# A change to a kernel

A Trainium2 kernel in Tile. Each change is traced through the code before it is run; then its result is given, and at the end why.

## The inputs

From the reference program:

~~~python
D_MODEL = 2048
BATCH = 1
SEQ = 256
DEPTH = 2
DEC_BATCH = 8
DEC_SEQ = 1
PAST_LEN = 2048
PAGE_SIZE = 128
N_EVEN = (DEPTH + 1) // 2
N_ODD = DEPTH // 2
MIX_HALF = D_MODEL // 2
RET_HEADS = 4
RET_DK = MIX_HALF // RET_HEADS
RET_CHUNK = 128
HG_HEADS = 8
HG_DK = MIX_HALF // HG_HEADS
HG_DV = MIX_HALF // HG_HEADS
HG_CHUNK = 64
S5_GROUP = 16
S5_GROUPS = D_MODEL // S5_GROUP
S5_STATE = 64
D_FF = -(-8 * D_MODEL // (3 * 256)) * 256
ROPE_BASE = 10000.0
EPS = 1e-6
kernel_name = "retention_hgrn2_s5_hybrid_step"
~~~

The reference program's inputs, by name, type and shape:

~~~text
x_prompt: float32 [1, 256, 2048]
x_sample: float32 [8, 1, 2048]
state_ret: float32 [1, 8, 4, 256, 256]
state_hgrn: float32 [1, 8, 8, 128, 128]
state_s5_re: float32 [1, 8, 128, 64]
state_s5_im: float32 [1, 8, 128, 64]
attn_norm_g: float32 [1, 2048]
w_in: float32 [1, 2048, 8192]
ret_gn_g: float32 [1, 1024]
hg_lb: float32 [3, 1024]
hg_gn_g: float32 [1, 1024]
w_out: float32 [1, 2048, 2048]
ssm_norm_g: float32 [1, 2048]
s5_lam_re: float32 [1, 128, 64]
s5_lam_im: float32 [1, 128, 64]
s5_log_dt: float32 [1, 128]
s5_b_re: float32 [1, 128, 64, 16]
s5_b_im: float32 [1, 128, 64, 16]
s5_c_re: float32 [1, 128, 16, 64]
s5_c_im: float32 [1, 128, 16, 64]
s5_d: float32 [1, 2048]
w_glu_a: float32 [1, 2048, 2048]
w_glu_b: float32 [1, 2048, 2048]
ffn_norm_g: float32 [2, 2048]
w_ffn_gate: float32 [2, 2048, 5632]
w_ffn_up: float32 [2, 2048, 5632]
w_ffn_down: float32 [2, 5632, 2048]
final_norm_g: float32 [2048]
~~~

## The kernel

This version passes the check below. Parts that the changes do not touch are left out, as marked.

~~~python
from contextlib import ExitStack
import numpy as np
import concourse.bacc as bacc
import concourse.bass as bass
import concourse.tile as tile
from concourse import mybir
from concourse.bass_utils import run_bass_kernel_spmd
F32 = mybir.dt.float32
F32R = mybir.dt.float32r
AF = mybir.ActivationFunctionType
OP = mybir.AluOpType
D = 2048
KT = 16
NP = 256
NS = 8
T = NP + NS
DFF = 5632
FT = DFF // 128
RH = 4
HH = 8
EPS = 1e-6
CHUNKS = ((0, 16), (16, 32), (32, 44))
KPERM = [0, 1, 2, 3, 4, 5, 8, 9, 10, 11, 12, 13, 14, 15, 6, 7]
C_MASK, C_KDEC, C_W = 0, 7 * 64, 7 * 64 + 8
P_G0, P_GF0, P_G1, P_GF1, P_GFIN, P_RGN, P_HGN, P_LB, P_W = 0, 16, 32, 48, 64, 80, 88, 96, 120
class Block:
    def __init__(self, evac, tag="acc", bufs=2):
        self.evac, self.tag, self.bufs = evac, tag, bufs
        self.done = self.total = 0
        self.acc = None
class Unit:
    def __init__(self, blk, ap, rhs):
        self.blk, self.ap, self.rhs = blk, ap, rhs
        self.nk = len(rhs)
        blk.total += self.nk
class Step:
    def __init__(self, ctx, tc):
        self.tc, self.nc = tc, tc.nc
        pool = lambda name, **kw: ctx.enter_context(tc.tile_pool(name=name, bufs=1, **kw))
# ... lines 40 to 44 left out
        self.mx = None
        self.units, self.order, self.active = [], [], []
        self.nd = self.nsp = 0
        self.extra = 0
        self.relief = 0
        self.every = 0
        self.acts = None
        self.hold = None
    def plan(self, segs):
        for u, a, b in segs:
            if a == 0:
                u.idx = len(self.units)
                self.units.append(u)
            self.order.append((u, a, b))
    def plan_blocks(self, blocks):
        for us in blocks:
            self.plan([(u, 0, u.nk) for u in us])
    def load(self, i):
        u = self.units[i]
        u.raw = self.wp.tile([128, 8, 128], F32, name="raw", bufs=4)[:, :u.nk]
        self.nc.sync.dma_start(u.raw, u.ap)
    def split(self, i):
        u = self.units[i]
        u.hi = self.wp.tile([128, 8, 128], F32R, name="whi", bufs=4)[:, :u.nk]
        u.lo = self.wp.tile([128, 8, 128], F32R, name="wlo", bufs=4)[:, :u.nk]
        self.nc.scalar.activation(u.hi, u.raw, AF.Copy)
        e = self.nc.vector
        if self.relief > 0:
            self.relief -= 1
            e = self.nc.gpsimd
        elif self.every and i % self.every == 0:
            e = self.nc.gpsimd
        e.tensor_sub(u.lo, u.raw, u.hi.bitcast(F32))
    def ahead(self, i):
        low = min([i] + [e[0].idx for e in self.order[:4] if not callable(e)])
        n = min(len(self.units), low + 4)
        m = min(len(self.units), low + 8)
        while self.nsp < min(i + 4, n) or self.nd < min(i + 8, m):
            if self.nd < min(self.nsp + 4, m):
                self.load(self.nd)
                self.nd += 1
            else:
                self.split(self.nsp)
                self.nsp += 1
    def stream(self):
        mm = self.nc.tensor.matmul
        while self.order:
            u = self.order.pop(0)
            if callable(u):
                u()
                continue
            u, a, b = u
            self.ahead(u.idx)
            k = u.blk
            if k.acc is None:
                k.acc = self.ps.tile([128, 512], F32, name=k.tag, bufs=k.bufs)[:, :T]
            for j in range(a, b):
                while u.rhs[j]() is None:
                    self.extra += 1
                    self.slot()
# ... lines 105 to 109 left out
            if k.done == k.total:
                if self.hold is None:
                    k.evac(k.acc)
                else:
                    self.hold.append((k.evac, k.acc))
            self.slot()
    def slot(self):
        for g in list(self.active):
            if next(g, "end") == "end":
                self.active.remove(g)
    def drain(self):
        while self.active:
            self.slot()
    def phase(self):
        if self.mx is not None:
            self.mxs.close()
        self.mxs = ExitStack()
        self.mx = self.mxs.enter_context(self.tc.tile_pool(name=f"mx{len(self.units)}", bufs=1))
    def pt(self, tag="t", bufs=2):
        return self.ps.tile([128, 512], F32, name="p" + tag, bufs=bufs)
    def st(self, tag, bufs=1, w=T, dt=F32):
        return self.mx.tile([128, w], dt, name=tag, bufs=bufs)
    def act_set(self, name):
        if self.acts != name:
            self.nc.scalar.preload_act_table_set(name)
        self.acts = name
    def act(self, out, in_, func, **kw):
        if func in (AF.Ln, AF.Exp):
            self.act_set("natural_log_exp_and_others")
        else:
            self.acts = None
        self.nc.scalar.activation(out, in_, func, **kw)
    def rstd(self, out, sq, scale=1.0, w=T, tag=""):
        V = self.nc.vector
        t = self.st("lnt" + tag, 1)[:, :w]
        self.act(t, sq, AF.Ln, scale=scale, bias=self.eps)
        self.act(out, t, AF.Exp, scale=-0.5)
        yield
        V.scalar_tensor_tensor(t, out, -0.5 * scale, out, op0=OP.mult, op1=OP.mult)
        V.scalar_tensor_tensor(t, sq, EPS / scale, t, op0=OP.add, op1=OP.mult)
        yield
        V.scalar_tensor_tensor(out, t, 1.5, out, op0=OP.add, op1=OP.mult)
    def setup(self):
        per, nc = self.per, self.nc
        self.par = per.tile([128, P_W], F32, name="par")
        self.ident = per.tile([128, 128], F32, name="ident")
        self.xh = per.tile([128, KT, T], F32R, name="xh")
        self.xl = per.tile([128, KT, T], F32R, name="xl")
        self.a2h = per.tile([128, KT, T], F32R, name="a2h")
        self.a2l = per.tile([128, KT, T], F32R, name="a2l")
        self.R = per.tile([128, T], F32, name="R")
        self.onesD = per.tile([128, 128], F32, name="onesD")
        nc.vector.memset(self.onesD, 1.0 / D)
        self.eps = per.tile([128, 1], F32, name="eps")
        nc.vector.memset(self.eps, EPS)
        self.xmov = [(lambda kt=kt: (self.xh[:, kt], self.xl[:, kt])) for kt in range(KT)]
    def big(self):
        return self.per.tile([128, KT, T], F32, name="x")
    def operand(self, kt, g):
        gk = self.par[:, g + kt:g + kt + 1]
        self.nc.scalar.activation(self.xh[:, kt], self.x[:, kt], AF.Copy, scale=gk)
        self.nc.vector.scalar_tensor_tensor(self.xl[:, kt], self.x[:, kt], gk, self.xh[:, kt].bitcast(F32),
                                            op0=OP.mult, op1=OP.subtract)
    def square(self, kt, ss):
        if kt == 0:
            self.nc.scalar.activation(ss, self.x[:, kt], AF.Square)
        else:
            sq = self.st("sq", 2)
            self.nc.scalar.activation(sq, self.x[:, kt], AF.Square)
            self.nc.vector.tensor_add(ss, ss, sq)
    def token_rstd(self, ss):
        p = self.pt()
        self.nc.tensor.matmul(p[:, :T], self.onesD, ss, start=True, stop=True)
        yield from self.rstd(self.R, p[:, :T])
    def norm(self, ss):
        self.hold = []
        def run():
            yield from self.token_rstd(ss)
            held, self.hold = self.hold, None
            for f, acc in held:
                f(acc)
        self.active.append(run())
def layer0(S, I, O):
    nc, per, mx = S.nc, S.per, S.mx
    V, A, G, PE = nc.vector, nc.scalar, nc.gpsimd, nc.tensor
    big, operand, square, token_rstd, xmov = S.big, S.operand, S.square, S.token_rstd, S.xmov
    xh, xl, a2h, a2l, R, par, ident = S.xh, S.xl, S.a2h, S.a2l, S.R, S.par, S.ident
    S.x = x = big()
    cst = mx.tile([128, C_W], F32, name="cst")
    ones = {D: S.onesD}
    for n in (1, 256):
        ones[n] = mx.tile([128, 128], F32, name=f"ones{n}")
        V.memset(ones[n], 1.0 / n)
    warm = mx.tile([128, 1], F32, name="warm")
    V.memset(warm, 0.0)
    ready = set()
    amov = [(lambda kt=kt: (a2h[:, kt], a2l[:, kt]) if kt in ready else None) for kt in KPERM]
    cosR = mx.tile([128, T], F32, name="cosR")
    sinR = mx.tile([128, T], F32, name="sinR")
    lb = mx.tile([128, HH], F32, name="lb")
    lb1 = mx.tile([128, HH], F32, name="lb1")
    qz = mx.tile([128, 2, NS, 32], F32, name="qz")
    G.memset(qz, 0.0)
    def finish(kt, a, sg):
        V.tensor_mul(a, a, sg)
        A.activation(a2h[:, kt], a, AF.Copy)
        yield
        V.tensor_sub(a2l[:, kt], a, a2h[:, kt].bitcast(F32))
        ready.add(kt)
    def bcast_rows(v, n, name):
        d = S.dr.tile([128 * n, NS], F32, name=name + "d", bufs=2)
        for i in range(n):
            G.dma_start(d[128 * i:128 * i + 128], v[i][:, NP:T])
        vb = mx.tile([128, 2048], F32, name="vb", bufs=1)[:, :128 * n * NS].rearrange("p (v s) -> p v s", s=NS)
        G.dma_start(vb, bass.AP(tensor=d.tensor, offset=d.offset, ap=[[0, 128], [NS, 128 * n], [1, NS]]))
        return vb
    def qz_fill(t, q):
        for h in range(2):
            V.tensor_copy(qz[:, t, 4 * h:4 * h + 4, h:h + 1],
                          q[:, NP + 4 * h:NP + 4 * h + 4].rearrange("p (s o) -> p s o", o=1))
# ... lines 230 to 243 left out
    def ret_sample(h, H):
        st = {}
        def fetch(t, c):
            st[t, c] = mx.tile([128, 4, 256], F32, name="st", bufs=4)
            G.dma_start(st[t, c], I["sret"][h, t, :, 4 * c:4 * c + 4])
        fetch(0, 0)
        fetch(0, 1)
        while "v1" not in H:
            yield
        vb = bcast_rows([H["v0"], H["v1"]], 2, "vr")
        for _ in range(3):
            yield
        while "kr1" not in H:
            yield
        def update(t, c):
            k, stc = H[f"kr{t}"], st[t, c]
            if c == 0:
                V.tensor_scalar(k[:, NP:], k[:, NP:], 1.0 / 16, None, op0=OP.mult)
            A.activation(stc, stc, AF.Copy, scale=gammas[h])
            for g in range(4):
                s = 4 * c + g
                V.scalar_tensor_tensor(stc[:, g], vb[:, :, s], k[:, NP + s:NP + s + 1], stc[:, g],
                                       op0=OP.mult, op1=OP.add)
        def read(t, c):
            for g in range(4):
                PE.matmul(p[32 * g:32 * g + 32, :256], qz[:, t, 4 * c + g], st[t, c][:, g], start=t == 0 and c == 0,
                          stop=t == 1 and c == 1, tile_position=(0, 32 * g))
            G.dma_start(O["o_sret"][h, t, :, 4 * c:4 * c + 4], st[t, c])
        fetch(1, 0)
        fetch(1, 1)
        for i in range(4):
            update(i // 2, i % 2)
            yield
        while "qr1" not in H:
            yield
        for t in range(2):
# ... lines 280 to 359 left out
    def hg_sample(h, H):
        st = mx.tile([128, NS, 128], F32, name="st", bufs=4)
# ... lines 362 to 365 left out
        for _ in range(3):
# ... lines 367 to 385 left out
    score = [mx.tile([128, 2, 128], F32, name=f"score{i}") for i in range(2)]
# ... lines 387 to 390 left out
    def hg_head(h, H):
# ... lines 392 to 398 left out
        P = {0: f[:, :NP]}
        def decay(l):
            Pv = P[l - 1].rearrange("p (b t) -> p b t", t=2)
            bc = lambda t: Pv[:, :, t:t + 1].to_broadcast([128, NP >> l, 1 << (l - 1)])
            kv, qv = halves(k, l - 1), halves(q, l - 1)
            V.tensor_mul(kv[:, :, 0, :], kv[:, :, 0, :], bc(1))
            V.tensor_mul(qv[:, :, 1, :], qv[:, :, 1, :], bc(0))
            off = NP - (NP >> (l - 1))
            P[l] = pw[:, off:off + (NP >> l)]
            V.tensor_mul(P[l], Pv[:, :, 0], Pv[:, :, 1])
# ... lines 409 to 476 left out
    def in_block(b, evac):
        blk = Block(evac)
        return [Unit(blk, I["w_in"][b, :, 8 * i:8 * i + 8, :], xmov[8 * i:8 * i + 8]) for i in range(2)]
    def rot_first(H, n):
        def f(acc):
            H[n + "c"], H[n + "s"] = H["big"][:, 0], H["big"][:, 1]
            V.tensor_mul(H[n + "c"], acc, cosR)
            V.tensor_mul(H[n + "s"], acc, sinR)
        return f
    def rot_second(H, n):
        def f(acc):
            u1, u2 = H["big"][:, 2], H["big"][:, 3]
            V.tensor_mul(u1, acc, sinR)
            V.tensor_mul(u2, acc, cosR)
            i = 4 if n == "q" else 6
            r0, r1 = H["big"][:, i], H["big"][:, i + 1]
            V.tensor_sub(r0, H[n + "c"], u1)
            V.tensor_add(r1, H[n + "s"], u2)
            H[n + "r0"], H[n + "r1"] = r0, r1
        return f
    def place(H, tag):
        if tag == 8:
            H["big"] = big()
        return H["big"][:, tag] if isinstance(tag, int) else S.st(tag, 2)
    def plain(H, n, tag):
        def f(acc):
            H[n] = place(H, tag)
            V.tensor_mul(H[n], acc, R)
        return f
    def silu(H, n, tag):
        def f(acc):
            t = S.st("pre", 1)
            V.tensor_mul(t, acc, R)
            H[n] = place(H, tag)
            S.act(H[n], t, AF.Silu)
        return f
    def forget(H, h):
        def f(acc):
            t = S.st("pre", 1)
            V.tensor_mul(t, acc, R)
            S.act(t, t, AF.Sigmoid)
            H["f"], H["k"] = S.st("hf", 2), S.st("hk", 2)
            V.tensor_scalar(H["f"], t, lb1[:, h:h + 1], lb[:, h:h + 1], op0=OP.mult, op1=OP.add)
            V.tensor_scalar(H["k"], H["f"], -1.0, 1.0, op0=OP.mult, op1=OP.add)
        return f
    heads, samples = [], []
    def ret_blocks(h):
        H = {}
        heads.append((ret_head, h, H))
        samples.append(ret_sample(h, H))
        return [in_block(16 + 2 * h, plain(H, "v0", 8)), in_block(17 + 2 * h, plain(H, "v1", 9)),
                in_block(8 + 2 * h, rot_first(H, "k")), in_block(9 + 2 * h, rot_second(H, "k")),
                in_block(2 * h, rot_first(H, "q")), in_block(2 * h + 1, rot_second(H, "q")),
                in_block(24 + 2 * h, silu(H, "g0", 10)), in_block(25 + 2 * h, silu(H, "g1", 11))]
    def hg_blocks(h):
        H = {}
        heads.append((hg_head, h, H))
        samples.append(hg_sample(h, H))
        return [in_block(48 + h, plain(H, "v", "hv")), in_block(40 + h, forget(H, h)),
                in_block(32 + h, silu(H, "q", "hq")), in_block(56 + h, silu(H, "g", "hg"))]
# ... lines 537 to 542 left out
    S.plan([(b[0], 0, 8) for b in blocks[:4]] + [(b[1], 0, 8) for b in blocks[:4]])
    S.plan_blocks(blocks[4:])
    SY = nc.sync
    u0 = S.units[0]
    u0.raw = S.wp.tile([128, 8, 128], F32, name="raw", bufs=4)
    u0.hi = S.wp.tile([128, 8, 128], F32R, name="whi", bufs=4)
    u0.lo = S.wp.tile([128, 8, 128], F32R, name="wlo", bufs=4)
# ... lines 550 to 563 left out
    S.nd = 4
    A.activation(warm, warm, AF.Copy)
    for kt in range(0, 8, 2):
# ... lines 567 to 570 left out
    vb = mx.tile([128, 2048], F32, name="vb", bufs=1)
    sp = [vb[:, 2 * T * i:2 * T * i + 2 * T] for i in range(3)]
    def squares(n):
        t = sp[n and 1 + n % 2]
        A.activation(t, x[:, 2 * n:2 * n + 2].rearrange("p a n -> p (a n)"), AF.Square)
        if n:
            G.tensor_add(sp[0], sp[0], t)
# ... lines 578 to 583 left out
    S.nsp = 4
# ... lines 585 to 588 left out
    S.hold = []
# ... lines 590 to 605 left out
        held, S.hold = S.hold, None
        for f, acc in held:
            f(acc)
    def lower_bounds():
        e = mx.tile([128, 4, HH], F32, name="lbe")
# ... lines 611 to 613 left out
        for r in range(3):
            V.tensor_sub(e[:, r], lbv[:, r], e[:, 3])
        S.act(e[:, :3], e[:, :3], AF.Exp)
        V.tensor_add(e[:, 3], e[:, 0], e[:, 1])
        V.tensor_add(e[:, 3], e[:, 3], e[:, 2])
        V.reciprocal(e[:, 3], e[:, 3])
        V.tensor_mul(lb, e[:, 0], e[:, 3])
        V.tensor_scalar(lb1, lb, -1.0, 1.0, op0=OP.mult, op1=OP.add)
    S.active.append(first_norm())
    xin = {}
    def fetch_x(nt):
        if nt < KT:
            xin[nt] = S.st("hv", 2)
            G.dma_start(xin[nt], I["xT"][:, nt])
    state = {"samp": True}
    def mixers():
# ... lines 630 to 632 left out
        for _ in range(4):
            yield
        while todo or mains or tails or samp or samples:
            if samp is None and samples:
                samp = samples.pop(0)
            if samp is not None and next(samp, "end") == "end":
                samp = None
            state["samp"] = samp is not None or samples
            for key in list(tails):
                if next(tails[key], "end") == "end":
                    del tails[key]
            if mains:
# ... lines 645 to 650 left out
                else:
                    mains.append((key, g))
            if not mains and todo:
                fn, h, H = todo[0]
                if ("qr1" if fn is ret_head else "q") in H:
# ... lines 656 to 658 left out
                    next(mains[0][1])
                    mains.append(mains.pop(0))
                    if not todo:
                        fetch_x(0)
                        fetch_x(1)
            yield
    S.every = 8
    S.active.append(mixers())
    def out_first(nt, g, ss):
        def f(acc):
            if nt == 0:
                S.x = big()
            V.tensor_add(S.x[:, nt], xin.pop(nt), acc)
            fetch_x(nt + 2)
            if nt == KT - 1:
                operand(nt, g)
                square(nt, ss)
            else:
                S.active.append(next_operand(nt, g, ss))
        return f
    def next_operand(nt, g, ss):
        yield
        operand(nt, g)
        square(nt, ss)
    ss1 = per.tile([128, T], F32, name="ssx", bufs=2)
# ... lines 684 to 688 left out
    def sampled():
        while state["samp"]:
            S.slot()
    for i, b in enumerate(ob[:6]):
        if i == 5:
            S.order.append(sampled)
        S.plan([(b[0], 0, 8)])
        if i in (0, 1, 2, 3):
            S.order.append(S.slot)
    S.plan([(b[1], i, j) for i, j in ((0, 4), (4, 6), (6, 8)) for b in ob[:4]])
    S.plan([(b[1], 0, 8) for b in ob[4:6]])
# ... lines 700 to 703 left out
MAGIC = 12582912.0
def cmul(V, o, a, b, t):
    V.tensor_mul(t[0], a[0], b[0])
    V.tensor_mul(t[1], a[1], b[1])
    yield
    V.tensor_sub(o[0], t[0], t[1])
    V.tensor_mul(t[0], a[0], b[1])
    yield
    V.tensor_mul(t[1], a[1], b[0])
    V.tensor_add(o[1], t[0], t[1])
    yield
def s5_tables(S, I):
    nc = S.nc
    V, A, G, PE = nc.vector, nc.scalar, nc.gpsimd, nc.tensor
    outer, inner = ExitStack(), ExitStack()
    mo = outer.enter_context(S.tc.tile_pool(name="s5o", bufs=1))
    mp = [inner.enter_context(S.tc.tile_pool(name="s5i", bufs=1))]
    new = lambda name, shape, bufs=1, dt=F32: mp[0].tile(shape, dt, name=name, bufs=bufs)
    keep = lambda name, shape: mo.tile(shape, F32, name=name)
    col = lambda name: new(name, [128, 64])
    prm = new("prm", [128, 3, 64])
    G.dma_start(prm, I["s5p"])
    dg, dcol = keep("dg", [128, 2, KT]), keep("dcol", [128, KT])
    G.dma_start(dg, I["s5dk"])
    G.tensor_mul(dcol, dg[:, 0], dg[:, 1])
    mask16 = keep("mask16", [128, 16])
    G.dma_start(mask16, I["mask16"])
    lr, li, ld = prm[:, 0], prm[:, 1], prm[:, 2]
    S.every = 3
    ts, tt, stt = V.tensor_scalar, V.tensor_tensor, V.scalar_tensor_tensor
    yield
    def vexp(x, e, em1):
        xc, k, r, p, s2 = (col(f"e{i}") for i in range(5))
        ts(xc, x, -87.0, 88.0, op0=OP.max, op1=OP.min)
        ts(k, xc, 1.4426950408889634, None, op0=OP.mult)
        ts(k, k, MAGIC, None, op0=OP.add)
        ts(k, k, -MAGIC, None, op0=OP.add)
        stt(r, k, -LN2H, xc, op0=OP.mult, op1=OP.add)
        stt(r, k, -LN2L, r, op0=OP.mult, op1=OP.add)
        yield
        ts(p, r, 1.0 / 40320, None, op0=OP.mult)
        for i in (5040, 720, 120, 24, 6, 2, 1):
            stt(p, p, 1.0 / i, r, op0=OP.add, op1=OP.mult)
            if i == 120:
                yield
        yield
        ts(k, k, 127.0, 8388608.0, op0=OP.add, op1=OP.mult)
        ki = new("ki", [128, 64], 1, mybir.dt.int32)
        V.tensor_copy(ki, k)
        s2 = ki.bitcast(F32)
        V.tensor_mul(p, p, s2)
        if e is not None:
            V.tensor_add(e, p, s2)
        if em1 is not None:
            ts(k, s2, -1.0, None, op0=OP.add)
            V.tensor_add(em1, p, k)
        yield
# ... lines 761 to 784 left out
    def double(s, cm):
        stt(p, cm, 1.0, s, op0=OP.add, op1=OP.mult)
        stt(cm, s, -2.0, s, op0=OP.mult, op1=OP.mult)
        ts(s, p, 2.0, None, op0=OP.mult)
# ... lines 789 to 793 left out
    G.memset(pw[:, 1, :, 0:1], 0.0)
    one = lambda v: v.rearrange("p (n o) -> p n o", o=1)
    ar, ai, am1 = col("ar"), col("ai"), col("am1")
    V.tensor_mul(am1, E, cm)
# ... lines 798 to 826 left out
    for _ in range(3):
# ... lines 828 to 845 left out
    mp[0] = inner.enter_context(S.tc.tile_pool(name="s5k", bufs=1))
    def rotations():
# ... lines 848 to 851 left out
        n = 1
        while n < 32:
            ts(cc, cm, 1.0, None, op0=OP.add)
            V.tensor_mul(p, cc, cc)
# ... lines 856 to 867 left out
            else:
                w = min(n, 8)
                for off in range(0, n, w):
                    t = [new(f"rt{i}", [128, 64, 8])[:, :, :w] for i in range(2)]
                    bc = lambda v: one(v).to_broadcast([128, 64, w])
                    yield from cmul(V, [rot[:, i, :, n + off:n + off + w] for i in range(2)],
                                    [rot[:, i, :, off:off + w] for i in range(2)], (bc(cc), bc(s)), t)
# ... lines 875 to 884 left out
    for i in range(2):
        G.memset(bz[i], 0.0)
        G.memset(kp[i], 0.0)
    S.wb, S.wc, S.bn = [], [], []
    exp4 = lambda v, n: v.rearrange("p q (o c) -> p q o c", o=1).to_broadcast([128, 4, n, 16])
    pow4 = lambda v, n: v.rearrange("p q (e o) -> p q e o", o=1).to_broadcast([128, 4, n, 16])
    def coefs(kt):
        bc = new("bc", [128, 5, 4, 16], 2)
        G.dma_start(bc, I["s5t"][kt])
        return bc
    def through(kt, Tt, W):
# ... lines 896 to 898 left out
        for q in range(4):
            for i in range(2):
                PE.matmul(p[32 * q:32 * q + 32, :128], Bz[:, i, q].rearrange("p r c -> p (r c)"),
                          Tt[:, i, q, :8].rearrange("p e c -> p (e c)"), start=i == 0, stop=i == 1,
                          tile_position=(0, 32 * q))
        A.activation(Kp[:, 112:], p[:, :128], AF.Copy)
# ... lines 905 to 908 left out
        d = S.dr.tile([128, 8, 256], F32, name=f"wb{kt}", bufs=1)
        S.wb.append(d)
        w = new("wbt", [128, 1024])
        wv = w.rearrange("p (q r i s) -> p i q r s", q=4, r=2, i=2)
        for i in range(2):
            p = S.pt()
            for q in range(4):
                PE.transpose(p[:, 128 * q:128 * q + 128], W[:, i, q].rearrange("p j c -> p (j c)"), S.ident)
            A.activation(wv[:, i], p.rearrange("p (q r s) -> p q r s", q=4, r=2), AF.Copy)
            yield
        for j in range(8):
            G.dma_start(d[16 * j:16 * j + 16, :, 128:].rearrange("c g x -> g c x"),
                        Kp[:, 16 * (7 - j):16 * (7 - j) + 128])
        G.dma_start(d[:, :, :128], w.rearrange("p (g x) -> p g x", g=8))
        if kt % 4 == 0:
            S.bn.append(S.dr.tile([128, 4, 128], F32, name=f"bn{kt // 4}", bufs=1))
        for q in range(4):
            G.dma_start(S.bn[-1][32 * q:32 * q + 32, kt % 4].rearrange("(c r) x -> c r x", r=2),
                        w[112:, 256 * q:256 * q + 256].rearrange("c (r x) -> c r x", r=2))
    S.every = 4
    pend = []
    def tick(turn=False):
        for g in list(pend):
            if next(g, "end") == "end":
                pend.remove(g)
        if turn:
            next(turns, None)
    for kt in range(KT):
# ... lines 937 to 947 left out
        for _ in cmul(G, [bb[:, i] for i in range(2)], [bc[:, i] for i in range(2)], c2, tm):
# ... lines 949 to 951 left out
        C, P = [exp4(bc[:, 2 + i], 9) for i in range(2)], [pow4(pw[:, i, q4], 9) for i in range(2)]
        Tt = new("T", [128, 2, 4, 9, 16], 2)
        scratch = lambda n: [new(f"t{i}", [128, 4, 9, 16])[:, :, :n] for i in range(2)]
        t = scratch(9)
        V.tensor_mul(t[0], C[0], P[0])
# ... lines 957 to 960 left out
        yield
        V.tensor_add(Tt[:, 0], t[0], t[1])
        tick()
        yield
# ... lines 965 to 970 left out
        yield
        V.tensor_sub(Tt[:, 1], t[0], t[1])
        tick()
        yield
        Bz = bz[kt % 2]
        for h in range(2):
            A.activation(Bz[64 * h:64 * h + 64, :, :, h], bb[64 * h:64 * h + 64], AF.Copy)
        d = S.dr.tile([128, 2, 4, 128], F32, name=f"wc{kt}", bufs=1)
        G.dma_start(d, Tt[:, :, :, 1:9].rearrange("p r q e c -> p r q (e c)"))
        S.wc.append(d)
        tick(True)
        yield
        W = new("W", [128, 2, 4, 8, 16])
        B, P = [exp4(bb[:, i], 8) for i in range(2)], [pow4(fall[:, i, q4], 8) for i in range(2)]
        t = scratch(8)
# ... lines 986 to 997 left out
        yield
        pend.append(through(kt, Tt, W))
    while pend:
        tick(True)
        yield
    S.k0 = S.dr.tile([128, KT, 16], F32, name="k0d", bufs=1)
    G.dma_start(S.k0, k0)
    for _ in turns:
        yield
    inner.close()
    inner = ExitStack()
    mp[0] = inner.enter_context(S.tc.tile_pool(name="s5h", bufs=1))
    cts = {}
    def fetch_ct(kt):
        if kt < KT:
            cts[kt] = new("ct", [128, 4, 128], 2)
            G.dma_start(cts[kt], I["s5c"][:, kt:kt + 4])
    fetch_ct(0)
    pa = S.pt()
    PE.transpose(pa[:64, :128], rar, S.ident)
    PE.transpose(pa[:64, 128:256], rai, S.ident)
    at = new("at", [64, 256])
    A.activation(at, pa[:64, :256], AF.Copy)
    ad = S.dr.tile([2, 4, 2, KT, 64], F32, name="ad", bufs=1)
    for r in range(2):
        for h in range(2):
            G.dma_start(ad[r, :, h].rearrange("q k x -> k q x"), at[:, 128 * r + 64 * h:128 * r + 64 * h + 64])
    yield
    S.ah = S.dr.tile([64, KT, 2, 64], F32, name="ah", bufs=1)
    py = S.pt("o", 1)
    mask2 = new("mask2", [128, 2])
    G.dma_start(mask2, I["mask2"])
    for h in range(2):
        a8 = new("a8", [64, 2, 8, 64])
        for r in range(2):
            G.dma_start(a8[:, r], bass.AP(tensor=ad.tensor, offset=ad.offset + 8192 * r + 512 * h,
                                          ap=[[1024, 8], [0, 8], [1, 512]]))
        h0 = new("h0", [64, 2, 8, 64])
        G.dma_start(h0, I["s5h"][:, :, 8 * h:8 * h + 8])
        for _ in range(3):
            yield
        t = [new(f"rt{i}", [64, 8, 64]) for i in range(2)]
        ah = new("ah", [64, 8, 2, 64])
        yield from cmul(V, [ah[:, :, r] for r in range(2)], [a8[:, r] for r in range(2)],
                        [h0[:, r] for r in range(2)], t)
        G.dma_start(S.ah[:, 8 * h:8 * h + 8], ah)
        yield
        for b in range(2):
            kt = 8 * h + 4 * b
            ct = cts.pop(kt)
            fetch_ct(kt + 4)
            A.activation(ct[64:], ct[64:], AF.Copy, scale=-1.0)
            yield
            pa = S.pt()
            for k in range(4):
                PE.transpose(pa[:, 64 * k:64 * k + 64], ah[:, 4 * b + k].rearrange("p r s -> p (r s)"), S.ident[:64, :64])
            hT = new("hT", [128, 256])
            A.activation(hT, pa[:, :256], AF.Copy)
            yield
            for k in range(4):
                o = 16 * (kt + k)
                for q in range(4):
                    PE.matmul(py[32 * q:32 * q + 32, o:o + 16], ct[:, k, 32 * q:32 * q + 32],
                              hT[:, 64 * k + 16 * q:64 * k + 16 * q + 16], start=True, stop=True,
                              tile_position=(0, 32 * q))
# ... lines 1063 to 1069 left out
    S.tables = True
def s5(S, I, O, ss, zready):
    nc, per, wp = S.nc, S.per, S.wp
    V, A, G, PE, SY = nc.vector, nc.scalar, nc.gpsimd, nc.tensor, nc.sync
    while not S.tables:
        yield
    pool = ExitStack()
    mp = pool.enter_context(S.tc.tile_pool(name="s5m", bufs=1))
    new = lambda name, shape, bufs=1: mp.tile(shape, F32, name=name, bufs=bufs)
    flat = lambda v: v.rearrange("p a b -> p (a b)")
    wcs = [new(f"wcs{i}", [128, 1024]) for i in range(8)]
    WB = {}
    ring = lambda name, dt: wp.tile([128, 8, 128], dt, name=name, bufs=4)
    def load_wb(kt, hs=(0, 1)):
        for h in hs:
# ... lines 1085 to 1094 left out
            else:
                o = {(1, 1): 12, (10, 0): 12, (10, 1): 0, (11, 0): 0, (11, 1): 4, (12, 0): 4, (12, 1): 8, (13, 0): 8, (13, 1): 12}[kt, h]
                t = flat((S.a2h, S.a2l)[h][:, o:o + 4].bitcast(F32))[:, :1024]
            WB[kt, h] = t.rearrange("p (g x) -> p g x", g=4)
            SY.dma_start(WB[kt, h], S.wb[kt][:, 4 * h:4 * h + 4])
    def load_wc(kt):
        if kt < KT:
            SY.dma_start(wcs[kt % 8], S.wc[kt].rearrange("p i q x -> p (i q x)"))
    for _ in range(4):
        yield
    for kt in range(2, 6):
# ... lines 1106 to 1120 left out
    for kt in range(KT):
# ... lines 1122 to 1125 left out
    fin = new("fin", [128, 2, 64])
    while S.X is None:
        yield
    for kt in range(2):
# ... lines 1130 to 1134 left out
    yield
    while S.nd < len(S.units):
        yield
    for kt in range(6, 8):
        load_wb(kt)
    while S.nsp < len(S.units):
        yield
    for kt in range(8, 10):
# ... lines 1143 to 1159 left out
    for _ in S.rstd(rj, ms, w=40):
        pass
    S.act_set("gelu_apprx_tanh_and_others")
    U, X = S.U, S.X
    Hb = [X[:, 1056 * i:1056 * i + 1056].rearrange("p (r a n) -> p r a n", r=2, a=16) for i in range(2)]
    tm = X[:, 3136:4160].rearrange("p (r x) -> p r x", r=2)
    def scale(e, a, b):
        u = U[:, a:b].rearrange("p k r (q n) -> p (k r q) n", q=4)
        e.tensor_mul(u, u, rj[:, :32].rearrange("p (o n) -> p o n", o=1).to_broadcast([128, 8 * (b - a), 32]))
# ... lines 1169 to 1176 left out
    def products(kb, ks=range(4)):
        for k in ks:
            p = S.pt()
            v = p.rearrange("p (b r x) -> p b r x", b=4, r=2)
            for r in range(2):
                for q in range(4):
                    PE.matmul(v[32 * q:32 * q + 32, :, r], U[:, 4 * kb + k, r, 32 * q:32 * q + 32],
                              WB[4 * kb + k, q // 2][:, 2 * (q % 2) + r].rearrange("p (b x) -> p b x", b=4),
                              start=r == 0, stop=True, tile_position=(0, 32 * q), skip_group_check=True)
            if k % 2 == 0:
                sB[kb, k // 2] = flat(ring("wlo", F32R).bitcast(F32))
            A.activation(sB[kb, k // 2][:, 512 * (k % 2):512 * (k % 2) + 512], p, AF.Copy)
    def to_states(kb, ks=range(4)):
        if 0 in ks:
            pT[kb] = [S.pt("a", 2) for _ in range(2)]
        for k in ks:
            for i in range(2):
                o = 512 * (k % 2) + 128 * i
                PE.transpose(pT[kb][i][:, 128 * k:128 * k + 128], sB[kb, k // 2][:, o:o + 128], S.ident)
    def inject(kb):
        pc[kb] = [S.pt("o", 1), S.pt("s", 1)]
        for r in range(2):
            for i in range(2):
                o = pc[kb][r][:, 256 * i:256 * i + 256].rearrange("p (k b x) -> p k b x", k=2, b=2)
                v = sB[kb, i].rearrange("p (k b r x) -> p k b r x", k=2, b=4, r=2)[:, :, 2:, r]
                if kb == 0:
                    PE.matmul(o, S.ident, v, start=i == 0, stop=True, skip_group_check=True)
                else:
                    A.activation(o, v, AF.Copy)
    mags = {}
    def multipliers(kb):
        mags[kb] = new("magx", [128, 16, 32])
        A.activation(mags[kb], S.mag8[:, 16 * kb:16 * kb + 16].rearrange("p (a o) -> p a o", o=1).to_broadcast([128, 16, 32]),
                     AF.Copy)
        G.memset(mags[kb][:, :, 0:1], 0.0)
    H = {}
    def turn(kb, a=0, b=512):
        if a == 0:
            H[kb, "w"] = [S.ps.tile([128, 512], F32, name="acc", bufs=2) if kb < 3 else S.pt() for _ in range(2)]
        c, s = (flat(S.rot[:, i, 16 * kb:16 * kb + 16])[:, a:b] for i in range(2))
        p = [v[:, a:b] for v in pT[kb]]
        w0, w1, t0, t1 = [v[:, a:b] for v in H[kb, "w"]] + [tm[:, i, a:b] for i in range(2)]
        V.tensor_mul(w0, p[0], c)
        V.tensor_mul(t0, p[1], s)
        V.tensor_mul(w1, p[1], c)
        V.tensor_mul(t1, p[0], s)
        V.tensor_add(w0, w0, t0)
        V.tensor_sub(w1, w1, t1)
# ... lines 1225 to 1240 left out
    def outputs(kb):
        for k in range(4):
            W = wcs[(4 * kb + k) % 8].rearrange("p (i q x) -> p i q x", i=2, q=4)
# ... lines 1244 to 1255 left out
    def activate(kb):
        for i in range(2):
            zs[kb, i] = new("zs", [128, 512], 2)
            for r in range(2):
                A.activation(zs[kb, i].rearrange("p (y r) -> p r y", r=2)[:, r], pc[kb][r][:, 256 * i:256 * i + 256],
                             AF.Gelu_apprx_tanh)
    def features(kb):
        for i in range(2):
            zt = new("zt", [128, 512], 2)
            V.transpose(zt, zs[kb, i])
            for k in range(2):
                kt = 4 * kb + 2 * i + k
                v = lambda t: t[:, kt, :NP].rearrange("p (n j) -> p j n", j=8)
                src = zt[:, 256 * k:256 * k + 256].rearrange("p (j n) -> p j n", j=8)
                A.activation(v(S.a2h), src, AF.Copy)
                (G if kb < 3 else V).tensor_sub(v(S.a2l), src, v(S.a2h).bitcast(F32))
    def sample():
        p = S.pt()
        for kt in range(KT):
# ... lines 1275 to 1291 left out
        A.activation(ys, ys, AF.Gelu_apprx_tanh)
        v = lambda t: t[:, :, NP:]
        A.activation(v(S.a2h), ys, AF.Copy)
        yield
        V.tensor_sub(v(S.a2l), ys, v(S.a2h).bitcast(F32))
    smp = sample()
    more = lambda: next(smp, None)
    multipliers(0)
    products(0, (0, 1, 2))
# ... lines 1301 to 1306 left out
    for kt in range(4):
# ... lines 1308 to 1343 left out
    for _ in range(2):
# ... lines 1345 to 1360 left out
def sample_states(S, I, O):
    nc = S.nc
    flat = lambda v: v.rearrange("p a b -> p (a b)")
    pool = ExitStack()
    mp = pool.enter_context(S.tc.tile_pool(name="s5s", bufs=1))
    mask8 = mp.tile([128, 8], F32, name="mask8")
    nc.sync.dma_start(mask8, I["mask8"])
    for kb in range(4):
        ah, bn = mp.tile([64, 4, 128], F32, name="ah"), mp.tile([128, 4, 128], F32, name="bn")
        nc.sync.dma_start(ah, S.ah[:, 4 * kb:4 * kb + 4].rearrange("p k r s -> p k (r s)"))
        nc.sync.dma_start(bn, S.bn[kb])
        um = mp.tile([128, 4, 8, NS], F32, name="um")
        nc.gpsimd.tensor_mul(um, mask8.rearrange("p (a g o) -> p a g o", a=1, o=1).to_broadcast([128, 4, 8, NS]),
                             S.us[:, 4 * kb:4 * kb + 4].rearrange("p k (o s) -> p k o s", o=1).to_broadcast(
                                 [128, 4, 8, NS]))
        for _ in range(4):
            yield
        p = S.pt()
        for k in range(4):
            nc.tensor.matmul(p[:64, 128 * k:128 * k + 128], flat(um[:, k]), bn[:, k], start=True, stop=True)
        nc.vector.tensor_add(flat(ah), flat(ah), p[:64])
        nc.sync.dma_start(O["o_s5s"][:, 4 * kb:4 * kb + 4], ah)
        yield
    pool.close()
def out_block(ap, mov, ev, n=2):
    blk = Block(ev)
    w = len(mov) // n
    return [Unit(blk, ap[:, w * i:w * i + w], mov[w * i:w * i + w]) for i in range(n)]
def ffn(S, I, layer, after):
    V, A = S.nc.vector, S.nc.scalar
    R = S.R
    hmov = [(lambda k=k: (S.a2h[:, k], S.a2l[:, k])) for k in range(KT)]
    def gate(H):
        def f(acc):
            t, H["s"] = S.st("pre", 2), S.st("sg", 2)
            V.tensor_mul(t, acc, R)
            S.act(H["s"], t, AF.Silu)
        return f
    def up(H, k):
        def f(acc):
            t = S.st("up", 2)
            V.tensor_mul(t, acc, R)
            V.tensor_mul(t, t, H["s"])
            A.activation(S.a2h[:, k], t, AF.Copy)
            V.tensor_sub(S.a2l[:, k], t, S.a2h[:, k].bitcast(F32))
        return f
    def down(nt, last):
        def f(acc):
            V.tensor_add(S.x[:, nt], S.x[:, nt], acc)
            if last:
                after(nt)
        return f
    blocks = []
    for a, b in CHUNKS:
        for k in range(a, b):
            H = {}
            blocks += [out_block(I["w_gu"][layer, k, 0], S.xmov, gate(H)),
                       out_block(I["w_gu"][layer, k, 1], S.xmov, up(H, k - a))]
        for nt in range(KT):
            blocks.append(out_block(I["w_dn"][layer, nt, :, a:b], hmov[:b - a], down(nt, b == FT)))
    S.plan_blocks(blocks)
def glu(S, I, zready, after):
    V, A = S.nc.vector, S.nc.scalar
    zmov = [(lambda k=k: (S.a2h[:, k], S.a2l[:, k]) if k in zready else None) for k in range(KT)]
    def lin(H):
        def f(acc):
            H["a"] = S.st("pre", 2)
            A.activation(H["a"], acc, AF.Copy)
        return f
    def sig(H, nt):
        def f(acc):
            t = S.st("sg", 2)
            S.act(t, acc, AF.Sigmoid)
            V.tensor_mul(t, t, H["a"])
            V.tensor_add(S.x[:, nt], S.x[:, nt], t)
            after(nt)
        return f
    pairs = []
    for nt in range(KT):
        H = {}
        pairs.append([out_block(I["w_glu"][nt, 0], zmov, lin(H)), out_block(I["w_glu"][nt, 1], zmov, sig(H, nt))])
    first = pairs[0] + pairs[1]
    for b in pairs[1]:
        b[0].blk.tag = "pa"
    S.plan([(b[0], 0, 8) for b in first] + [(b[1], 0, 4) for b in first] + [(b[1], 4, 8) for b in first])
    for p in pairs[2:]:
        S.plan_blocks(p)
def build(ctx, tc, I, O):
    S = Step(ctx, tc)
# ... lines 1450 to 1452 left out
    ssx = lambda: S.per.tile([128, T], F32, name="ssx", bufs=2)
    def into_norm(g, ss):
        def after(nt):
            S.operand(nt, g)
            S.square(nt, ss)
        return after
    zready = set()
    S.tables, S.X = False, None
    ss = layer0(S, I, O)
    ss1 = []
    def into_ffn0():
        S.drain()
        S.phase()
        S.mag8 = S.mx.tile([128, 64], F32, name="mag8")
        S.rot = S.mx.tile([128, 2, 64, 32], F32, name="rot")
        S.y0 = S.mx.tile([128, KT, NS], F32, name="y0")
        S.us = S.mx.tile([128, KT, NS], F32, name="us")
        ss1.append(ssx())
        S.norm(ss)
        S.active.append(early())
    gen = s5(S, I, O, ss1, zready)
    def early():
        yield from s5_tables(S, I)
        for v in gen:
            if v == "last":
                return
            yield
    def rows(nt):
        if nt == 0:
            S.act_set("natural_log_exp_and_others")
            S.U = S.per.tile([128, KT, T], F32, name="xh").rearrange("p a b -> p (a b)")[:, :4096].rearrange(
                "p (k r n) -> p k r n", k=KT, r=2)
            S.X = S.per.tile([128, KT, T], F32, name="xl").rearrange("p a b -> p (a b)")
        t = S.X[:, 2112 + 256 * (nt % 4):2112 + 256 * (nt % 4) + 256]
        nc.vector.transpose(t.rearrange("p (j c) -> p j c", j=8), S.x[:, nt, :NP].rearrange("p (n j) -> p j n", j=8))
        yield
        yield
        p = S.pt()
        for r in range(2):
            nc.tensor.transpose(p[:, 128 * r:128 * r + 128], t[:, r::2], S.ident)
        nc.scalar.activation(S.U[:, nt].rearrange("p r n -> p (r n)"), p[:, :256], AF.Copy)
    def after_ffn0(nt):
        if nt < KT - 1:
            S.square(nt, ss1[0])
        else:
            S.last = S.st("sq", 2)
            nc.scalar.activation(S.last, S.x[:, nt], AF.Square)
        g = rows(nt)
        next(g)
        S.active.append(g)
    S.order.append(into_ffn0)
    ffn(S, I, 0, after_ffn0)
    S.stream()
    S.drain()
    S.wide = S.units[-1].lo
    ss2 = ssx()
    def after_glu(nt):
        if nt == 0:
            S.xh = S.per.tile([128, KT, T], F32R, name="xh")
            S.xl = S.per.tile([128, KT, T], F32R, name="xl")
        S.operand(nt, P_GF1)
        S.square(nt, ss2)
    ss3, y = [], []
    def into_ffn1():
        ss3.append(ssx())
        S.norm(ss2)
        S.active.append(sample_states(S, I, O))
    def after_all(nt):
        if nt == KT - 3:
            S.act_set("natural_log_exp_and_others")
        if nt == 0:
            y.append(S.per.tile([128, KT, T], F32, name="xh"))
        if nt < KT - 1:
            S.square(nt, ss3[0])
        else:
            S.last = S.st("sq", 2)
            nc.scalar.activation(S.last, S.x[:, nt], AF.Square)
        nc.scalar.activation(y[0][:, nt], S.x[:, nt], AF.Copy, scale=S.par[:, P_GFIN + nt:P_GFIN + nt + 1])
    glu(S, I, zready, after_glu)
    for v in gen:
        if v == "glu":
            break
    S.active.append(gen)
    S.order.append(into_ffn1)
    ffn(S, I, 1, after_all)
    S.stream()
# ... lines 1539 to 1541 left out
    for _ in S.rstd(S.R, p[:, :T]):
        pass
    y = y[0]
    for a, b, e in ((0, 1, nc.vector), (1, 2, nc.vector), (2, 4, nc.vector), (4, 6, nc.gpsimd), (6, 8, nc.vector),
                    (8, 10, nc.vector), (10, 12, nc.gpsimd), (12, 14, nc.vector), (14, 16, nc.vector)):
        e.tensor_mul(y[:, a:b], y[:, a:b], S.R.rearrange("p (o n) -> p o n", o=1).to_broadcast([128, b - a, T]))
        nc.sync.dma_start(O["o_y"][:, a:b], y[:, a:b])
    S.mxs.close()
def host(inputs):
    f = lambda n: np.asarray(inputs[n])
    A = {}
    perm = np.arange(D).reshape(64, 2, 16).transpose(0, 2, 1).reshape(-1)
# ... lines 1554 to 1556 left out
    def wblk(w, k, n):
        return np.ascontiguousarray(w.reshape(k, 128, n, 128).transpose(2, 1, 0, 3))
    A["w_in"] = wblk(f("w_in")[0][perm], KT, 64)
    A["w_out"] = wblk(f("w_out")[0].reshape(KT, 128, D)[KPERM].reshape(D, D)[:, perm], KT, KT)
    col = lambda v: v.reshape(-1, 128).T
    A["par"] = np.ascontiguousarray(np.concatenate(
        [col(f("attn_norm_g")[0][perm]), col(f("ffn_norm_g")[0][perm]), col(f("ssm_norm_g")[0][perm]), col(f("ffn_norm_g")[1][perm]),
# ... lines 1564 to 1587 left out
    A["w_glu"] = np.stack([wblk(f("w_glu_a")[0][perm][:, perm], KT, KT), wblk(f("w_glu_b")[0][perm][:, perm], KT, KT)], 1)
    pair = lambda v: np.moveaxis(v.reshape(64, 2, 64, *v.shape[2:]), 0, 2).reshape(128, 64, *v.shape[2:])
    ld = np.broadcast_to(f("s5_log_dt")[0][:, None], (128, 64))
    A["s5p"] = np.ascontiguousarray(np.stack([pair(v) for v in (f("s5_lam_re")[0], f("s5_lam_im")[0], ld)], 1))
# ... lines 1592 to 1598 left out
    A["s5c"] = np.ascontiguousarray(np.stack(cT).reshape(2, KT, 4, 2, 64, 16).transpose(0, 4, 1, 2, 5, 3).reshape(128, KT, 128))
    h0 = np.stack([f("state_s5_re")[0], f("state_s5_im")[0]]).reshape(2, NS, KT, 8, 64)
    A["s5h"] = np.ascontiguousarray(h0.transpose(3, 1, 0, 2, 4).reshape(64, 2, KT, 64))
    A["mask16"] = (t[:, None] % 16 == np.arange(16)).astype(np.float32)
    A["mask2"] = (t[:, None] % 2 == np.arange(2)).astype(np.float32)
# ... lines 1604 to 1606 left out
OUT = {"o_sret": (RH, 2, 128, NS, 256), "o_shg": (HH, 128, NS, 128), "o_pret": (RH, 2, 128, 256), "o_phg": (HH, 128, 128),
       "o_s5p": (128, 2, 64), "o_s5s": (64, KT, 128), "o_y": (128, KT, T)}
def kernel(**inputs):
    arrays = host(inputs)
    nc = bacc.Bacc("TRN2", target_bir_lowering=False, num_devices=1)
    I = {n: nc.dram_tensor(n, a.shape, mybir.dt.from_np(a.dtype), kind="ExternalInput").ap() for n, a in arrays.items()}
    O = {n: nc.dram_tensor(n, s, F32, kind="ExternalOutput").ap() for n, s in OUT.items()}
# ... lines 1614 to 1627 left out
~~~

## The check

Each version is built for the chip and then run in the instruction-level simulator with its race detector on. The run must end, and the outputs must be finite and agree with the reference within bounds. A version can fail by a data race, a semaphore race, a deadlock, NaN or inf, wrong values, a read of memory that it has not written, or a refusal by the build. The simulator fills memory that was never written with NaN and refuses most reads of bytes that still belong to an earlier tile. Tile gives a tile its slot at its first write; tiles of one tag take their slots in the order in which the code first writes them, while other ready work may be reordered; a deadlock over slots is found when the kernel is built. The race detector takes semaphore waits and drains, with what follows from them, as order. Queue order serves between TensorE's matmuls and transposes, except in the row-tile case below; on another engine it does not order a compute instruction's write after an earlier compute instruction's read, whatever the distance. It also counts as data races, when nothing orders them, two engines on one PSUM bank and 32-partition quadrant, reads included; two matmuls from different row tiles of one tiling mode into one bank and quadrant; and two Pool instructions in which different Q7 cores both read or both write the same 16 partitions, the cores being counted from each operand's start partition. A wait on an engine's compute instruction covers its earlier compute instructions. Most reads of SBUF or PSUM bytes last written under another tensor's name are refused, padding included.

## Change 1, to the kernel above

~~~diff
--- before.py
+++ after.py
@@ -50,6 +50,7 @@
         self.every = 0
         self.acts = None
         self.hold = None
+        self.later = []
     def plan(self, segs):
         for u, a, b in segs:
             if a == 0:
@@ -114,11 +115,14 @@
                     self.hold.append((k.evac, k.acc))
             self.slot()
     def slot(self):
+        later, self.later = self.later, []
+        for f in later:
+            f()
         for g in list(self.active):
             if next(g, "end") == "end":
                 self.active.remove(g)
     def drain(self):
-        while self.active:
+        while self.active or self.later:
             self.slot()
     def phase(self):
         if self.mx is not None:
@@ -729,7 +733,7 @@
     mask16 = keep("mask16", [128, 16])
     G.dma_start(mask16, I["mask16"])
     lr, li, ld = prm[:, 0], prm[:, 1], prm[:, 2]
-    S.every = 3
+    S.every = 0
     ts, tt, stt = V.tensor_scalar, V.tensor_tensor, V.scalar_tensor_tensor
     yield
     def vexp(x, e, em1):
@@ -916,16 +920,16 @@
                 PE.transpose(p[:, 128 * q:128 * q + 128], W[:, i, q].rearrange("p j c -> p (j c)"), S.ident)
             A.activation(wv[:, i], p.rearrange("p (q r s) -> p q r s", q=4, r=2), AF.Copy)
             yield
+        yield
         for j in range(8):
-            G.dma_start(d[16 * j:16 * j + 16, :, 128:].rearrange("c g x -> g c x"),
+            nc.sync.dma_start(d[16 * j:16 * j + 16, :, 128:].rearrange("c g x -> g c x"),
                         Kp[:, 16 * (7 - j):16 * (7 - j) + 128])
-        G.dma_start(d[:, :, :128], w.rearrange("p (g x) -> p g x", g=8))
+        nc.sync.dma_start(d[:, :, :128], w.rearrange("p (g x) -> p g x", g=8))
         if kt % 4 == 0:
             S.bn.append(S.dr.tile([128, 4, 128], F32, name=f"bn{kt // 4}", bufs=1))
         for q in range(4):
-            G.dma_start(S.bn[-1][32 * q:32 * q + 32, kt % 4].rearrange("(c r) x -> c r x", r=2),
+            nc.sync.dma_start(S.bn[-1][32 * q:32 * q + 32, kt % 4].rearrange("(c r) x -> c r x", r=2),
                         w[112:, 256 * q:256 * q + 256].rearrange("c (r x) -> c r x", r=2))
-    S.every = 4
     pend = []
     def tick(turn=False):
         for g in list(pend):
@@ -976,7 +980,7 @@
         for h in range(2):
             A.activation(Bz[64 * h:64 * h + 64, :, :, h], bb[64 * h:64 * h + 64], AF.Copy)
         d = S.dr.tile([128, 2, 4, 128], F32, name=f"wc{kt}", bufs=1)
-        G.dma_start(d, Tt[:, :, :, 1:9].rearrange("p r q e c -> p r q (e c)"))
+        nc.sync.dma_start(d, Tt[:, :, :, 1:9].rearrange("p r q e c -> p r q (e c)"))
         S.wc.append(d)
         tick(True)
         yield
@@ -1003,6 +1007,8 @@
     S.k0 = S.dr.tile([128, KT, 16], F32, name="k0d", bufs=1)
     G.dma_start(S.k0, k0)
     for _ in turns:
+        yield
+    for _ in range(4):
         yield
     inner.close()
     inner = ExitStack()
@@ -1010,9 +1016,10 @@
     cts = {}
     def fetch_ct(kt):
         if kt < KT:
-            cts[kt] = new("ct", [128, 4, 128], 2)
+            cts[kt] = new("ct", [128, 4, 128], 4)
             G.dma_start(cts[kt], I["s5c"][:, kt:kt + 4])
-    fetch_ct(0)
+    for kt in range(0, KT, 4):
+        fetch_ct(kt)
     pa = S.pt()
     PE.transpose(pa[:64, :128], rar, S.ident)
     PE.transpose(pa[:64, 128:256], rai, S.ident)
@@ -1027,15 +1034,20 @@
     py = S.pt("o", 1)
     mask2 = new("mask2", [128, 2])
     G.dma_start(mask2, I["mask2"])
+    a8s, h0s = [], []
     for h in range(2):
-        a8 = new("a8", [64, 2, 8, 64])
+        a8 = new("a8", [64, 2, 8, 64], 2)
         for r in range(2):
             G.dma_start(a8[:, r], bass.AP(tensor=ad.tensor, offset=ad.offset + 8192 * r + 512 * h,
                                           ap=[[1024, 8], [0, 8], [1, 512]]))
-        h0 = new("h0", [64, 2, 8, 64])
+        h0 = new("h0", [64, 2, 8, 64], 2)
         G.dma_start(h0, I["s5h"][:, :, 8 * h:8 * h + 8])
-        for _ in range(3):
-            yield
+        a8s.append(a8)
+        h0s.append(h0)
+    for _ in range(6):
+        yield
+    for h in range(2):
+        a8, h0 = a8s[h], h0s[h]
         t = [new(f"rt{i}", [64, 8, 64]) for i in range(2)]
         ah = new("ah", [64, 8, 2, 64])
         yield from cmul(V, [ah[:, :, r] for r in range(2)], [a8[:, r] for r in range(2)],
@@ -1045,7 +1057,6 @@
         for b in range(2):
             kt = 8 * h + 4 * b
             ct = cts.pop(kt)
-            fetch_ct(kt + 4)
             A.activation(ct[64:], ct[64:], AF.Copy, scale=-1.0)
             yield
             pa = S.pt()
@@ -1394,16 +1405,18 @@
         def f(acc):
             t, H["s"] = S.st("pre", 2), S.st("sg", 2)
             V.tensor_mul(t, acc, R)
-            S.act(H["s"], t, AF.Silu)
+            S.later.append(lambda: S.act(H["s"], t, AF.Silu))
         return f
     def up(H, k):
         def f(acc):
             t = S.st("up", 2)
             V.tensor_mul(t, acc, R)
             V.tensor_mul(t, t, H["s"])
-            A.activation(S.a2h[:, k], t, AF.Copy)
-            V.tensor_sub(S.a2l[:, k], t, S.a2h[:, k].bitcast(F32))
+            S.later.append(lambda: parts(k, t))
         return f
+    def parts(k, t):
+        A.activation(S.a2h[:, k], t, AF.Copy)
+        V.tensor_sub(S.a2l[:, k], t, S.a2h[:, k].bitcast(F32))
     def down(nt, last):
         def f(acc):
             V.tensor_add(S.x[:, nt], S.x[:, nt], acc)
@@ -1487,6 +1500,8 @@
         nc.vector.transpose(t.rearrange("p (j c) -> p j c", j=8), S.x[:, nt, :NP].rearrange("p (n j) -> p j n", j=8))
         yield
         yield
+        if nt < KT - 1:
+            yield
         p = S.pt()
         for r in range(2):
             nc.tensor.transpose(p[:, 128 * r:128 * r + 128], t[:, r::2], S.ident)
~~~

### Trace

1. Hunks in order.
 - `Step.__init__`: new list `self.later`.
 - `slot`: flushes `later` before stepping `active`. `drain` also runs while `later` is non-empty.
 - `s5_tables`: `S.every` 3 becomes 0, and `S.every = 4` goes (engine of the `whi`/`wlo` split).
 - `through`: one more yield. The writes to `wb{kt}` and `bn` move from the Pool queue to the sync queue, as does `wc{kt}`.
 - After `turns`: four yields before `inner.close()`.
 - `ct`: 2 buffers become 4, all fetched at once. `a8` and `h0`: 1 becomes 2, loads hoisted, six yields.
 - `ffn`: the Silu into `sg`, and the two writes to `a2h`/`a2l`, are deferred through `S.later`.
 - `rows`: a third yield for `nt < 15`.

2. `slot` and `drain`. The list is swapped out before the calls, so each closure runs once. An entry appended by a generator inside a slot is not run in that slot, because the flush stands above the `active` loop. It runs at the start of the next slot. `drain` cannot leave entries behind.

3. `S.every = 0`. `split` tests `elif self.every and ...`, so zero is short-circuited and no modulo by zero occurs. The subtract goes to the Vector engine unless `relief` is positive. Operands are unchanged and legal there. This closes.

4. Queue moves. `nc` is bound in `s5_tables` by `nc = S.nc`, and `through` is nested in it. Both sides are F32, so no cast is asked for, and the Trainium skill ties only casts, accumulation and indirect forms to the Pool queue. `wb`, `wc` and `bn` are DRAM tiles read later by sync DMAs. The skill says that two DMAs on one queue are not ordered, so the order must come from completion semaphores. Those tiles are tracked, and the reads are traced after `S.tables = True`, so the waits are generated. This closes.

5. The extra yield in `through`. Does a later generator overwrite `Kp` or `w` before the DMAs are traced? `Bz` and `Kp` alternate by `kt`, and three printed ticks advance `pend` per `kt`. The visible body has a yield after each of two transposes, then the new one. Lines 896 to 898, 905 to 908 and 986 to 997 are left out, so the exact overlap cannot be formed. `while pend` finishes all generators before `inner.close()`. No printed line shows a fault.

6. `ct`, `a8`, `h0`. Fetches are kt = 0, 4, 8, 12, four tiles in four buffers. `cts.pop(kt)` for h = 0, 1 and b = 0, 1 takes 0, 4, 8, 12. Each tile is written by its DMA before the in-place activation on `ct[64:]`. `a8` is [64, 2, 8, 64], 4096 bytes per partition, so one more buffer adds 4 KiB. `h0` adds 4 KiB and two `ct` add 2 × 2048 bytes. That is 12 KiB in pool `s5h`, opened after `s5i` and `s5k` close. The total cannot be formed from the printed lines. The `ad` writes are traced before the `a8` reads. Indices close.

7. `rows`. The ring in `S.X` has four pieces, `nt % 4`. The transpose is written at the evacuation, and the piece is read on the third slot after it. A down block has two units and so two slots, and the piece is rewritten four blocks, or eight slots, later. So piece `nt` is read before `nt + 4` writes it. For nt = 14 the slots after its second unit, after unit 15a and after unit 15b finish it. nt = 15 keeps two yields and finishes after it. This closes.

8. `up` without hold. The down blocks read `a2h[:, k]` and `a2l[:, k]`. Those writes come from `parts(k, t)`, flushed by `self.slot()` directly after the evacuation in `stream`, before the next entry's matmuls. `k` and `t` are arguments or locals of each call, so late binding is harmless. For a middle gate/up pair, gate evacuates, slot flushes the Silu, the first half of up runs, and then up evacuates and reads `H["s"]`. This closes.

9. The same pair under `hold`. `into_ffn0` drains, then `S.norm(ss)` sets `hold = []` and puts `run()` first in `active`. The callable gets no slot. `out_block` gives two units per block, eight k each, with one slot after each entry.
 - Unit 0 (gate 0, first half): its slot takes `run` to the first yield of `rstd`.
 - Unit 1 (gate 0, second half): done, so `(evac, acc)` goes into `hold`. Its slot takes `run` to the second yield.
 - Unit 2 (up 0, first half): its slot first flushes `later`, which is empty. Then `run` resumes, writes R, sets `hold` to None and calls `f(acc)` for gate 0. This creates `sg`, writes `pre`, and executes `S.later.append(lambda: S.act(H["s"], t, AF.Silu))`. The flush of this slot has passed.
 - Unit 3 (up 0, second half): done, and `self.hold is None`, so `k.evac(k.acc)` runs at once, before `self.slot()`.

10. Who has written `H["s"]` at that moment? `up` executes `V.tensor_mul(t, t, H["s"])`. The only writer is the Silu lambda, still in `later`, flushed by the slot that follows. The dictionary entry exists, so Python raises nothing. The multiply is traced ahead of the first write, and dependencies follow trace order, so no edge makes it wait for the Silu. At best the Silu waits for the multiply.

11. Could another slot fall between? The rhs wait loop calls `slot()` only when an operand is None, and `xmov` always returns a pair. Lines 105 to 109 are left out; the printed remainder shows one slot per entry. `early()` does not call `slot` in its printed part. So the multiply for k = 0 of layer 0 reads `sg` before any write. `into_ffn1` uses the same `norm` and the same two-unit blocks, and meets the same sequence.

12. Forecast. The deferral is sound for steady pairs, but the held gate 0 is evacuated inside a slot whose flush is already over. The read of unwritten `sg` follows from the trace on every schedule. The builder may object to a tile without a slot, or the simulator may refuse the read. The unformed totals of steps 5 and 6 are only possible faults. The first failure is expected to be the read of a tile that was never written.

Verdict before the run: it reads memory that it has not written, or goes out of bounds (chance of passing: 6 in 100).

### Result

The version read memory that it had not written, or went out of bounds.

~~~text
RuntimeError: Attempt to read data for sbuf tensor sg_7196 (id: 833) accessed memory that's potentially conflicting with
  - st_5607 (line 251, 
~~~

## Trying a fix

Steps 9 and 10 found it: the held gate 0 queues the Silu after the flush of unit 2's slot, so the multiply of `up` reads `sg_7196` unwritten. The bytes last belonged to `st_5607` (line 251). The message is cut there. `norm` must flush after every held evacuation, covering both layers.

~~~diff
--- before.py
+++ after.py
@@ -115,8 +115,10 @@
                     self.hold.append((k.evac, k.acc))
             self.slot()
-    def slot(self):
+    def flush(self):
         later, self.later = self.later, []
         for f in later:
             f()
+    def slot(self):
+        self.flush()
         for g in list(self.active):
             if next(g, "end") == "end":
@@ -193,4 +195,5 @@
             for f, acc in held:
                 f(acc)
+                self.flush()
         self.active.append(run())
 def layer0(S, I, O):
~~~

The Silu of held gate 0 is now traced inside `run`, right after its multiply by R, so unit 3's `up` finds `sg` written. Steady pairs keep their deferral through `slot`. No tile or buffer is added. What remains is what the first fault could hide: the overlap of the longer `through` with left-out lines. It is unproven but plausible as it stands. Chance of passing: 80 in 100.

The patched version passed the check.

The run confirms that the flush in `norm` cures the fault; the patched version was not run on a chip. It gives up the deferral of the held gate 0's Silu only. By the printed lines one evacuation is held per `norm`, so one flush after the loop would do the same. The printed `hold` loop of `layer0` queues nothing in `later`. The moved DMAs, extra yields and larger buffers passed together; none was tested alone.

## Why change 1 failed

The rule that decides the case is that most reads of a tile, this Vector multiply's included, are refused unless the tile is written in the code before them; it comes from the check and the message. Dependencies follow that order, so no generated wait can bring a later write ahead of the read.

Before the change, `gate` called `S.act(H["s"], t, AF.Silu)` inside the evacuation itself, so a held gate had written `sg` by the time `f(acc)` returned. A chip would be harmed: by the code the multiply takes leftover bytes as the activated gate and carries them through `parts` into the down product (not run).

The trace in hindsight. Steps 9 and 10 decided it.

Step 5 is false in "has a yield after each of two transposes": the loops over `i` and `q` issue eight, with one yield per group of four.

The result settles step 12's doubt between a builder objection and a simulator refusal: the kernel was built and the read was refused. The patched version passes without touching the `s5_tables`, `through`, `ct` or `rows` edits, so the check does not object to the overlap that step 5 left to unprinted lines, nor to the space that step 6 could not total. Step 11 rested partly on left-out lines in `stream`. Its claim that `into_ffn1` meets the same sequence was not tested alone, since the first refusal ended the failing run and the patch covers both norms.

To carry over. When a write is deferred to a queue that is flushed at the head of a slot, check each evacuation that a generator makes inside the slot, such as held ones, and whether a reader is traced before the next flush.
